# A change to a kernel

A Trainium2 kernel in Tile. Each change is traced through the code before it is run; then its result is given, and at the end why.

## The inputs

From the reference program:

~~~python
D_MODEL = 1024
BATCH = 1
SEQ = 1024
DEPTH = 1
HEAD_DIM = 64
A_GROUPS = 12
A_WIDTH = A_GROUPS * HEAD_DIM
A_CHUNK = 128
B_BLOCKS = 12
B_WIDTH = 768
B_BLOCK_DIM = B_WIDTH // B_BLOCKS
B_CONV = 4
RG_C = 8.0
C_HEADS = 12
C_WIDTH = C_HEADS * HEAD_DIM
C_CONFIGS = ((128, 1), (512, 4), (2048, 16))
ATT_BLOCK = 128
N_BUCKETS = 32
MAX_DISTANCE = 2048
N_BRANCH = 3
D_FF = 2816
FFN_CONV = 3
EPS = 1e-6
NEG_INF = -1e30
IN_COLS = 2 * A_WIDTH + 2 * B_WIDTH + 3 * C_WIDTH + N_BRANCH * D_MODEL
kernel_name = "hybrid_gated_parallel_mixers"
_first_inputs = setup_inputs
~~~

The reference program's inputs, by name, type and shape:

~~~text
x: float32 [1, 1024, 1024]
c: float32 [1, 1024]
w_ada: float32 [1, 1024, 6144]
b_ada: float32 [1, 6144]
norm1: float32 [1, 1024]
w_in: float32 [1, 1024, 8448]
a_ln: float32 [1, 768]
a_ws: float32 [1, 12, 128, 128]
a_bs: float32 [1, 12, 128]
b_conv_w: float32 [1, 4, 768]
b_conv_b: float32 [1, 768]
b_wa: float32 [1, 12, 64, 64]
b_ba: float32 [1, 768]
b_wx: float32 [1, 12, 64, 64]
b_bx: float32 [1, 768]
b_lam: float32 [1, 768]
rel_table: float32 [32, 12]
p_a: float32 [1, 768, 1024]
p_b: float32 [1, 768, 1024]
p_c: float32 [1, 768, 1024]
w_out: float32 [1, 1024, 1024]
norm2: float32 [1, 1024]
f_wgate: float32 [1, 1024, 2816]
f_wup: float32 [1, 1024, 2816]
f_conv_w: float32 [1, 3, 2816]
f_conv_b: float32 [1, 2816]
f_wdown: float32 [1, 2816, 1024]
final_norm: float32 [1024]
~~~

## The kernel

This version passes the check below. Parts that the changes do not touch are left out, as marked.

~~~python
import math
from contextlib import ExitStack
import numpy as np
import concourse.bass as bass
import concourse.tile as tile
from concourse import mybir
from concourse._compat import with_exitstack
from concourse.masks import make_identity
F32 = mybir.dt.float32
F32R = mybir.dt.float32r
BF16 = mybir.dt.bfloat16
AF = mybir.ActivationFunctionType
OP = mybir.AluOpType
PSUM = bass.MemoryType.PSUM
DRAM = bass.MemoryType.DRAM
P = 128
S = 1024
D = 1024
KD = D // P
NT = S // P
HALF = 512
W = 768
KW = W // P
NH = 12
# ... lines 25 to 27 left out
EPS = 1e-6
COL = dict(au=0, av=768, bx=1536, bg=2304, cq=3072, ck=3840, cv=4608, z=5376)
RW = 384
CSPLIT = 4
# ... lines 32 to 41 left out
def shape_constants():
# ... lines 43 to 46 left out
    add = np.zeros((2, RW), np.float32)
    for cfg, (ok, dil) in enumerate(((near, 1), (near | hop, 4))):
        bucket = _t5_bucket(np.maximum(delta, 0) * dil)
        onehot[bucket[ok], cfg, np.arange(RW)[ok]] = 1.0
        add[cfg] = np.where(ok, 0.0, BIG)
    add[1] += np.where(near & hop, -math.log(2.0), 0.0).astype(np.float32)
    return {"k_onehot": onehot, "k_add": np.ascontiguousarray(np.broadcast_to(add[None], (P, 2, RW)))}
def bcast_rows(ap, parts, n):
    return bass.AP(tensor=ap.tensor, offset=ap.offset, ap=[[0, parts], [1, n]])
@with_exitstack
def trunk(ctx: ExitStack, tc: tile.TileContext, I: dict, out: bass.AP, dbg=None):
    nc = tc.nc
    pe, act, dve, pool = nc.tensor, nc.scalar, nc.vector, nc.gpsimd
    for n in ("w_ada", "b_ada", "norm1", "w_in", "a_ln", "a_ws", "a_bs", "b_conv_w", "b_conv_b", "b_wa", "b_ba",
              "b_wx", "b_bx", "b_lam", "p_a", "p_b", "p_c", "w_out", "norm2", "f_wgate", "f_wup", "f_conv_w",
              "f_conv_b", "f_wdown", "x"):
        I[n] = I[n][0]
    x = I["x"]
    const = ctx.enter_context(tc.tile_pool(name="const", bufs=1))
    dram = ctx.enter_context(tc.tile_pool(name="dram", bufs=1, space=DRAM))
    ring = ctx.enter_context(tc.tile_pool(name="ring", bufs=1))
# ... lines 68 to 78 left out
    z_scr = {n: rows_scr(n, KW) for n in ("au", "bx", "bg")}
    qk_scr = {n: [dram.tile(sh, F32, name=f"{n}{h}_scr") for h in range(NH)]
              for n, sh in (("q", [2, 2, HD, S]), ("k", [2, HD, S]))}
    g_scr = rows_scr("g", 3 * KD)
    o_scr = {b: rows_scr(f"o{b}", KW) for b in "abc"}
    x2_scr = rows_scr("x2", NT)
    ff_scr = rows_scr("ff", KF)
    def rstd_of(ms, eps_, pl):
        t = pl.tile([P, 1], F32, name="rstd", tag="rstd", bufs=4)
        pool.tensor_scalar(t, ms, eps_, None, op0=OP.add)
        pool.tensor_tensor(t, t, mhalf[:, :1], op=OP.pow)
        return t
    def split_to(h, l, src, l_eng, h_eng=None):
        if h_eng is dve:
            dve.tensor_copy(h, src)
        else:
            act.activation(h, src, AF.Copy)
        l_eng.tensor_tensor(l, src, h.bitcast(F32), op=OP.subtract)
    def kview(w, c0, n, r0=0, r1=None):
        return w[r0:r1, c0:c0 + n].rearrange("(k p) c -> p k c", p=P)
    def raw_tile(view, shape):
        raw = ring.tile([P] + shape, F32, tag="raw", bufs=4, name="raw")
        nc.sync.dma_start(raw, view)
        return raw
    def ring_split(src, shape, l_eng):
        h = ring.tile([P] + shape, F32R, tag="wh", bufs=8, name="wh")
        l = ring.tile([P] + shape, F32R, tag="wl", bufs=8, name="wl")
        split_to(h, l, src, l_eng)
        return h, l
# ... lines 108 to 154 stand in the diff
            j = 0
            for k in range(4):
                th, tl = tcomb[tn][k]
                for a, b in ((wh, th), (wh, tl), (wl, th)):
# ... lines 159 to 165 stand in the diff
            pass
    def unit_ts(gb, tcomb, views, ot):
        raws = [raw_tile(v, [4, 256]) for v in views]
# ... lines 169 to 176 stand in the diff
                    banks[t2][bk] = gb()
                if outs[t2] is None:
                    outs[t2] = ot()
                for i in range(2):
                    t = 2 * t2 + i
                    sl = slice(t * P, t * P + P)
                    j = 0
                    for k in range(4):
                        th, tl = tcomb[tn][k]
                        wh, wl = wc[k // 2]
                        for a, b in ((th, wh), (th, wl), (tl, wh)):
                            pe.matmul(banks[t2][bk][:, 256 * i:256 * i + 256], a[:, sl], b[:, k % 2, :],
# ... lines 189 to 195 stand in the diff
    def gb1(bk=None):
        return pp.tile([P, HALF], F32, tag="g", bufs=6, name="g")
    def mb1():
# ... lines 199 to 227 stand in the diff
        pool.memset(rows, 0.0)
        r0 = 0
        for n_, ap in parts:
            nc.gpsimd.dma_start(rows[r0:r0 + ap.shape[0]], ap)
            at[n_] = r0
            r0 += ap.shape[0]
        return rows
    def vec(n_):
        return I[n_].rearrange("(k p) -> k p", p=P)
    def taps(n_):
        return I[n_].rearrange("j (k p) -> (j k) p", p=P)
    rows0 = row_block([("b_ada", vec("b_ada")), ("norm1", vec("norm1")), ("norm2", vec("norm2")),
                       ("b_conv_w", taps("b_conv_w")), ("b_conv_b", vec("b_conv_b")), ("b_ba", vec("b_ba")),
                       ("b_bx", vec("b_bx")), ("b_lam", vec("b_lam"))], "rows0")
    rows1 = row_block([("f_conv_w", taps("f_conv_w")), ("f_conv_b", vec("f_conv_b")), ("a_bs", I["a_bs"])], "rows1")
    act.activation(crow, crow, AF.Silu)
    pt = mb1()
    pe.transpose(pt[:, :8], crow, ident[:8, :8])
    cond = const.tile([P, 8], F32, name="cond")
    dve.tensor_copy(cond, pt[:, :8])
    cols = []
    for rows in (rows0, rows1):
        pt = mb1()
        pe.transpose(pt[:, :P], rows, ident)
        col = const.tile([P, P], F32, name=f"cols{len(cols)}")
        dve.tensor_copy(col, pt[:, :P])
        cols.append(col)
# ... lines 255 to 258 left out
    def ada_part(pl, third, q):
        acc = pl.tile([P, 256], F32, tag="adaa", bufs=1, name="adaa")
        col = third * D + 256 * q
        for kh in range(2):
            wt = raw_tile(kview(I["w_ada"], col, 256, 512 * kh, 512 * kh + 512), [4, 256])
            for i in range(4):
                k = 4 * kh + i
                if k == 0:
                    dve.tensor_scalar(acc, wt[:, i], cond[:, k:k + 1], None, op0=OP.mult)
                else:
                    dve.scalar_tensor_tensor(acc, wt[:, i], cond[:, k:k + 1], acc, op0=OP.mult, op1=OP.add)
        return acc
    def ada_cols(pl, dst, third, q):
        acc = ada_part(pl, third, q)
        pt = mb1()
        for j in range(2):
            pe.matmul(pt[:, j:j + 1], acc[:, j * P:(j + 1) * P], ones[:, 0:1], start=True, stop=True)
        dve.tensor_tensor(dst[:, 2 * q:2 * q + 2], pt[:, 0:2], c0("b_ada", 8 * third + 2 * q, 2), op=OP.add)
    def rms(xt, pl, junk):
        ms = pl.tile([P, 1], F32, tag="ms", bufs=4, name="ms")
        act.activation(junk, xt, AF.Square, scale=1.0 / math.sqrt(D), accum_out=ms)
        return rstd_of(ms, EPS, pl)
    mod1 = const.tile([P, 2, 8], F32, name="mod1")
    mod2 = const.tile([P, 2, 8], F32, name="mod2")
    def scale_cols(mod, norm, q):
# ... lines 284 to 301 stand in the diff
        for k in range(1, KD):
            dve.scalar_tensor_tensor(acc, early[third, q, k], cond[:, k:k + 1], acc, op0=OP.mult, op1=OP.add)
        pt = mb1()
# ... lines 305 to 318 stand in the diff
            for i in range(4):
# ... lines 320 to 357 stand in the diff
                    post(m, j + i)
                    continue
                if post:
                    post(m)
                nc.scalar.dma_start(dst[j + i], m.rearrange("p a b -> p (a b)"))
            if between:
                between.pop(0)()
    def func(f, scale=1.0):
        return lambda m: act.activation(m, m, f, scale=scale)
    def project_rows(j):
        cc = [512 * j, 512 * j + 256]
        dsts = [(v_scr, COL["cv"], c, None) if c < W else (av_scr, COL["av"], c - W, AF.Gelu_apprx_tanh) for c in cc]
        views = [kview(I["w_in"], col + c, 256, 512 * kh, 512 * kh + 512)
                 for (_, col, c, _) in dsts for kh in range(2)]
        outs = unit_ts(gb1, tcomb, views, ot2)
        for t2 in range(2):
            for m, (dst, _, c, f) in zip(outs[t2], dsts):
                if f:
                    act.activation(m, m, f)
                for h in range(2):
                    r0 = h * HALF + 2 * t2 * P
                    nc.scalar.dma_start(dst[r0:r0 + 2 * P, c:c + 256].rearrange("(a p) c -> p a c", p=P),
                                        m[:, h].rearrange("p (a c) -> p a c", a=2))
    def bias_tables(pl):
        onehot = pl.tile([NB, 2, RW], F32, name="onehot")
        nc.gpsimd.dma_start(onehot, I["k_onehot"])
        rel = pl.tile([NB, NH], F32, name="rel")
        nc.gpsimd.dma_start(rel, I["rel_table"])
        relx = pl.tile([NB, NH, NB], F32, name="relx")
        dve.tensor_scalar(relx, rel[:, :, None].to_broadcast([NB, NH, NB]), -1.0, None, op0=OP.mult)
        for cfg in range(2):
            addt = pl.tile([P, RW], F32, tag="addt", bufs=2, name="addt")
            nc.gpsimd.dma_start(addt, I["k_add"][:, cfg, :])
            for g in range(3):
# ... lines 392 to 394 left out
                t = pl.tile([P, RW], F32, tag="btab", bufs=2, name="btab")
                dve.tensor_tensor(t, pt[:, :RW], addt, op=OP.add)
                nc.scalar.dma_start(b_scr[cfg * NH + 4 * g:cfg * NH + 4 * g + 4, :]
                                    .rearrange("h (i u) -> (h i) u", u=RW), t)
    def recurrence_consts(rg):
        lam = c0("b_lam", 0, KW)
        sp = rg.tile([P, KW], F32, name="sp")
# ... lines 402 to 405 left out
        dve.tensor_scalar(sp, zz, 0.0, None, op0=OP.max)
        dve.tensor_tensor(zz, zz, lam, op=OP.min)
        act.activation(zz, zz, AF.Exp)
        dve.tensor_scalar(w2, zz, 2.0, None, op0=OP.add)
# ... lines 410 to 412 left out
        dve.tensor_scalar(zz, w2, 2.0 / 19, 2.0 / 17, op0=OP.mult, op1=OP.add)
        for j in range(15, 0, -2):
            dve.tensor_tensor(zz, zz, w2, op=OP.mult)
            dve.tensor_scalar(zz, zz, 2.0 / j, None, op0=OP.add)
        dve.tensor_tensor(zz, zz, w_, op=OP.mult)
        dve.tensor_tensor(sp, sp, zz, op=OP.add)
        spp = rg.tile([P, KW], F32, name="spp")
        spn = rg.tile([P, KW], F32, name="spn")
        dve.tensor_scalar(spp, sp, 8.0, None, op0=OP.mult)
        dve.tensor_scalar(spn, sp, -8.0, None, op0=OP.mult)
        return spp, spn
    def recurrence(rg, ct, spp, spn):
# ... lines 425 to 429 left out
        nc.sync.dma_start(xp[:, 3:], z_scr["bx"][ct])
        bd = rg.tile([P, 2, P], F32, tag="bd", bufs=1, name="bd")
        pool.memset(bd, 0.0)
        for g, wn in enumerate(("b_wa", "b_wx")):
            for b in range(2):
                nc.sync.dma_start(bd[64 * b:64 * b + 64, g, 64 * b:64 * b + 64], I[wn][2 * ct + b])
        xv = rt("xv", "xv")[:, :S]
        dve.tensor_scalar(xv, xp[:, 3:], c0("b_conv_w", 3 * KW + ct), c0("b_conv_b", ct), op0=OP.mult, op1=OP.add)
        for j in range(3):
            dve.scalar_tensor_tensor(xv, xp[:, j:j + S], c0("b_conv_w", j * KW + ct), xv, op0=OP.mult, op1=OP.add)
        rr = rt("rr", "rr")[:, :S]
        ii = rt("ii", "ii")[:, :S]
        for g, (dst, bn) in enumerate(((rr, "b_ba"), (ii, "b_bx"))):
            for h in range(2):
                pt = mb1()
                pe.matmul(pt, bd[:, g, :], xv[:, HALF * h:HALF * h + HALF], start=True, stop=True)
                act.activation(dst[:, HALF * h:HALF * h + HALF], pt, AF.Sigmoid, bias=c0(bn, ct))
        aa = rt("xp", "aa")[:, :S]
        th = rt("th", "th")[:, :S]
        act.activation(aa, rr, AF.Exp, scale=spn[:, ct:ct + 1])
        act.activation(th, rr, AF.Tanh, scale=spp[:, ct:ct + 1])
        dve.tensor_tensor(rr, aa, aa, op=OP.mult)
        dve.scalar_tensor_tensor(th, rr, 1.0, th, op0=OP.add, op1=OP.mult)
# ... lines 453 to 457 left out
        dve.tensor_tensor_scan(hs, aa, xv, 0.0, op0=OP.mult, op1=OP.add)
        gg = rt("rr", "gg")[:, :S]
        nc.sync.dma_start(gg, z_scr["bg"][ct])
        dve.tensor_tensor(gg, gg, hs, op=OP.mult)
        nc.sync.dma_start(o_scr["b"][ct], gg)
    def spatial_gating(sg):
        stats = sg.tile([P, NT, 2], F32, name="stats")
        for t in range(NT):
            row = sg.tile([P, D], F32, tag="vs", bufs=1, name="row")[:, :W]
# ... lines 467 to 472 left out
            rs = rstd_of(mv[:, 1:2], EPS, sg)
            pool.tensor_copy(stats[:, t, 0:1], mv[:, 0:1])
            pool.tensor_copy(stats[:, t, 1:2], rs)
# ... lines 476 to 479 left out
        for ct in range(KW):
            rows = slice(ct * P, ct * P + P)
            wr = sg.tile([P, 2, P], F32, tag="wr", bufs=1, name="wr")
            nc.sync.dma_start(wr, I["a_ws"][2 * ct:2 * ct + 2].rearrange("g t s -> t g s"))
# ... lines 484 to 490 left out
            nc.sync.dma_start(lnb, bcast_rows(I["a_ln"][rows], P, P))
            vs = sg.tile([P, NT, P], F32, tag="vs", bufs=1, name="vs")
            nc.sync.dma_start(vs, av_scr[:, rows].rearrange("(t p) c -> p t c", p=P))
            for t in range(NT):
                dve.tensor_scalar(vs[:, t, :], vs[:, t, :], stats[:, t, 0:1], stats[:, t, 1:2], op0=OP.subtract,
                                  op1=OP.mult)
            dve.tensor_tensor(vs, vs, lnb[:, None, :].to_broadcast([P, NT, P]), op=OP.mult)
            uu = sg.tile([P, S], F32, tag="uu", bufs=1, name="uu")
            nc.sync.dma_start(uu, z_scr["au"][ct])
            sv = sg.tile([P, NT, P], F32, tag="sv", bufs=1, name="sv")
            for i in range(2):
                pt = mb1()
                pe.matmul(pt, wst[:, i, :], vs[:, :, HD * i:HD * i + HD], start=True, stop=True)
                act.activation(sv[:, :, HD * i:HD * i + HD], pt.rearrange("p (n c) -> p n c", c=HD), AF.Identity,
                               bias=c1("a_bs", 2 * ct + i))
            for h in range(2):
                pt = mb1()
                for n in range(4):
                    pe.transpose(pt[:, n * P:(n + 1) * P], sv[:, 4 * h + n, :], ident)
                sl = slice(HALF * h, HALF * h + HALF)
                dve.tensor_tensor(uu[:, sl], uu[:, sl], pt, op=OP.mult)
            nc.sync.dma_start(o_scr["a"][ct], uu)
    g_rows = {2: dram.tile([1, D], F32, name="g1_scr"), 5: dram.tile([1, D], F32, name="g2_scr")}
    def ada_row(pl, third, q, bank):
        row = pl.tile([1, 256], F32, tag="grow", bufs=1, name="grow")
        c = third * D + q * 256
        nc.sync.dma_start(row, I["b_ada"][c:c + 256].rearrange("(o n) -> o n", o=1))
        acc = ada_part(pl, third, q)
        pt = bank()
        pe.matmul(pt[0:1, :256], ones[:, 0:1], acc, start=True, stop=True)
        dve.tensor_tensor(row, row, pt[0:1, :256], op=OP.add)
# ... lines 522 to 528 stand in the diff
        recurrence(rg, 0, spp, spn)
        for j in range(3):
            project_rows(j)
            recurrence(rg, 1 + j, spp, spn)
        project(COL["au"], z_scr["au"], func(AF.Gelu_apprx_tanh))
        recurrence(rg, 4, spp, spn)
        recurrence(rg, 5, spp, spn)
    with tc.tile_pool(name="sg", bufs=1) as sg, tc.tile_pool(name="hl", bufs=1) as hlp:
        def store_heads(name, ix, j, t):
            for i in range(2):
                nc.scalar.dma_start(qk_scr[name][2 * j + i][ix], t[HD * i:HD * i + HD, :])
        def parts(m, scale, eng):
            mf = m.rearrange("p a b -> p (a b)")
            h = hlp.tile([P, S], F32R, tag="hl", bufs=2, name="hl")
            act.activation(h, mf, AF.Copy, scale=scale)
            h = h.bitcast(F32)
            if scale == 1.0:
                eng.tensor_tensor(mf.bitcast(F32R), mf, h, op=OP.subtract)
            else:
                eng.scalar_tensor_tensor(mf.bitcast(F32R), mf, scale, h, op0=OP.mult, op1=OP.subtract)
            return h, mf
        def post_q(m, j):
            for c, src in enumerate(parts(m, -0.125, dve)):
                store_heads("q", (1, c), j, src)
                dst = hlp.tile([P, S], F32, tag="hl", bufs=2, name="hlp")
                act.activation(dst.rearrange("p (t r i) -> p t r i", t=NT, r=4),
                               src.rearrange("p (t i r) -> p t r i", t=NT, r=4), AF.Copy)
                store_heads("q", (0, c), j, dst)
        def post_k(m, j):
            for c, src in enumerate(parts(m, 1.0, pool)):
                store_heads("k", (c,), j, src)
        project(COL["z"], g_scr, func(AF.Sigmoid), j1=4)
        spatial_gating(sg)
        project(COL["cq"], None, post_q)
        project(COL["ck"], None, post_k)
    hd_s = ctx.enter_context(ExitStack())
    hd = hd_s.enter_context(tc.tile_pool(name="hd", bufs=1))
    with tc.tile_pool(name="ad", bufs=1) as ad:
        def late(a):
            third, q = (4, 3, 2)[a // 4], a % 4
            if third == 2:
                ada_row(ad, 2, q, mb1)
            else:
                ada_cols(ad, mod2[:, 4 - third, :], third, q)
        project(COL["z"], g_scr, func(AF.Sigmoid), [lambda a=a: (late(a), late(a + 1)) for a in range(0, 12, 2)], 4, 16)
        for q in range(2):
            scale_cols(mod2, "norm2", q)
    def load_head(h):
        def tl():
            return hd.tile([P, 2, S], F32R, tag="qk", bufs=2, name="qk") if h % 2 == 0 else \
                wk.tile([P, 2, S], F32R, tag="ot", bufs=2, name="qk")
        qq, kk = tl(), tl()
        nc.gpsimd.dma_start(qq, qk_scr["q"][h].rearrange("a c b s -> (c b) a s"))
        for i in range(2):
            nc.gpsimd.dma_start(kk[HD * i:HD * i + HD], qk_scr["k"][h].rearrange("c b s -> b c s"))
        qp, qn, kh, kl = qq[:, 0], qq[:, 1], kk[:, 0], kk[:, 1]
        bt = hd.tile([P, 2, 256], F32, tag="bt", bufs=2, name="bt")
        for cfg in range(2):
            row = b_scr[cfg * NH + h:cfg * NH + h + 1, :]
            for q in range(4):
                if cfg == 0:
                    src = bass.AP(tensor=row.tensor, offset=row.offset + 127 - q, ap=[[RW - 4, 32], [1, 256]])
                else:
                    src = bass.AP(tensor=row.tensor, offset=row.offset + 127 - 32 * q, ap=[[RW - 1, 32], [1, 256]])
                nc.sync.dma_start(bt[32 * q:32 * q + 32, cfg, :], src)
        return qp, qn, kh, kl, bt
    project(COL["z"], g_scr, func(AF.Sigmoid), (), 16, 20)
    head0 = load_head(0)
    project(COL["z"], g_scr, func(AF.Sigmoid), (), 20, 3 * KD)
    x1.close()
    ps1.close()
    ps2 = ctx.enter_context(ExitStack())
    pq = ps2.enter_context(tc.tile_pool(name="ps2", bufs=1, space=PSUM))
    ps2a = ctx.enter_context(ExitStack())
    pqa = ps2a.enter_context(tc.tile_pool(name="ps2a", bufs=1, space=PSUM, side="right"))
    def gbank(name="g"):
        return pq.tile([P, HALF], F32, tag="g", bufs=2, name=name)
    def tbank(name="t"):
        return pq.tile([P, HALF], F32, tag="t", bufs=2, name=name)
    def sbank(name="s"):
        return pqa.tile([P, HALF], F32, tag="s", bufs=2, name=name)
    def obank(name="o"):
        return pqa.tile([P, HALF], F32, tag="o", bufs=2, name=name)
    mp_s = ctx.enter_context(ExitStack())
    mrg = [mp_s.enter_context(tc.tile_pool(name=f"mrg{h}", bufs=1, side="right")) for h in range(2)]
    mp = mp_s.enter_context(tc.tile_pool(name="mp", bufs=1, side="right"))
    merged = [mp.tile([P, S], F32, tag="m", bufs=8, name="m") for _ in range(KD)]
    def oT(h):
        return mrg[h].tile([P, HALF], F32R, tag="oT", bufs=2 * KW, name="oT")
    def load_branch(b, h, ks):
        res = {}
        for k in ks:
            hh, ll = oT(h), oT(h)
            raw = ll.bitcast(F32)
            nc.sync.dma_start(raw, o_scr[b][k][:, HALF * h:HALF * h + HALF])
# ... lines 624 to 626 left out
    MORDER = [(0, 0), (1, 0), (0, 1), (1, 1)] + [(c, h) for c in range(2, 6) for h in range(2)] \
        + [(6, 0), (7, 0), (6, 1), (7, 1)]
    def merge(b, zi, emit, xs, then=None, k0=0, k1=KW, chunk=6):
# ... lines 630 to 632 left out
        def load(co):
            gate = raw_tile(g_scr[zi * KD + co], [S])
# ... lines 635 to 638 left out
        order = [(0, 0), (0, 1), (1, 0), (1, 1)] * (b == "a") + MORDER[4 * (b == "a"):]
        for at_, (co, h) in enumerate(order):
# ... lines 641 to 643 left out
            gate, ws = loaded[co]
# ... lines 645 to 647 left out
            for k in range(n):
                wh, wl = ws[k // g]
                xh, xl = xs[k0 + k, h]
# ... lines 651 to 662 left out
        dve.tensor_tensor(gate, pt, gate, op=OP.mult)
        pool.tensor_tensor(merged[co][:, sl], merged[co][:, sl], gate, op=OP.add)
    def load_values(ap, hp):
        rows = slice(P * hp, P * hp + P)
        v1 = ap.tile([P, NT, P], F32, tag="v1", bufs=2, name="v1")
# ... lines 668 to 674 left out
    def head_steps(ap, h, pairs):
# ... lines 676 to 684 left out
        def logits(s_):
# ... lines 686 to 705 left out
            for cfg, idx, of, n in todo:
                dve.tensor_tensor_reduce(out=pm[:, of:of + n], in0=sb[:, of:of + n], in1=bt[:, cfg, 256 - n:],
                                         scale=1.0, scalar=3e38, op0=OP.add, op1=OP.min,
                                         accum_out=stt[:, cfg, 0, idx:idx + 1])
                act.activation(pm[:, of:of + n], pm[:, of:of + n], AF.Exp, scale=-1.0,
                               bias=stt[:, cfg, 0, idx:idx + 1], accum_out=stt[:, cfg, 1, idx:idx + 1])
# ... lines 712 to 781 left out
        for s_ in range(7):
            yield h + DQ * s_, lambda s_=s_: logits(s_)
        yield h + DQ * 6 + 0.02, factors
        for s_ in range(7):
# ... lines 786 to 799 left out
    with tc.tile_pool(name="att", bufs=1) as ap, tc.manual_schedule(engines={mybir.EngineType.PE}):
        pairs, xlast = {}, {}
        fill = filler()
        steps = [(t, 1, f) for h in range(NH) for t, f in head_steps(ap, h, pairs)]
# ... lines 804 to 806 left out
        for _, _, f in sorted(steps, key=lambda x_: x_[:2]):
            f()
        for _ in fill:
# ... lines 810 to 819 left out
        raw = raw_tile(kview(I["p_c"], 256 * q, 256, CSPLIT * P, W), [KW - CSPLIT, 256])
        pc.append(ring_split(raw, [KW - CSPLIT, 256], (dve, pool)[q % 2]))
    for h in range(2):
        for co in range(KD):
            nc.sync.dma_start(mhl[co][h][1].bitcast(F32), g_scr[2 * KD + co][:, HALF * h:HALF * h + HALF])
    for h in range(2):
        for co in range(KD):
            sl = slice(HALF * h, HALF * h + HALF)
# ... lines 828 to 830 left out
            for k in range(KW - CSPLIT):
                wh, wl = pc[co // 2]
                xh, xl = xlast[CSPLIT + k, h]
                for a_, b_ in ((wh, xh), (wh, xl), (wl, xh)):
# ... lines 835 to 837 left out
            tmp = ring_tmp([HALF])
            dve.tensor_tensor(tmp, pt, ml.bitcast(F32), op=OP.mult)
            dve.tensor_tensor(tmp, merged[co][:, sl], tmp, op=OP.add)
            split_to(mh, ml, tmp, pool)
    mp_s.close()
    xc2p = x2s.enter_context(tc.tile_pool(name="xc2", bufs=1, side="right"))
    xc2 = {n: xc2m for n in mtag}
    xc2.update({n: xc2p for n in ("B11", "B21", "T1")})
    with tc.tile_pool(name="xh", bufs=1, side="right") as xh_:
        gl_s = ctx.enter_context(ExitStack())
        gl = gl_s.enter_context(tc.tile_pool(name="gl", bufs=1))
        g1b = gl.tile([P, D], F32, name="g1b")
        nc.sync.dma_start(g1b, bcast_rows(g_rows[2], P, D))
        tcomb2 = {n: [None] * 4 for n in ("B11", "B21", "B22", "T1", "T2", "T3", "T4")}
        xlow = [None] * KD
        for h in range(2):
            x2 = [gl.tile([P, D], F32, tag="x2", bufs=4, name="x2") for _ in range(4)]
            for i in range(4):
                nc.scalar.dma_start(x2[i], x[(4 * h + i) * P:(4 * h + i + 1) * P, :])
            for c in range(4):
                cs = slice(256 * c, 256 * c + 256)
                ws = []
                for kh in range(2):
                    raw = raw_tile(kview(I["w_out"], 256 * c, 256, 512 * kh, 512 * kh + 512), [4, 256])
                    ws += [ring_split(raw[:, 2 * p:2 * p + 2, :], [2, 256], (dve, pool)[p]) for p in range(2)]
                for i in range(4):
                    pt = gbank("go")
                    j = 0
                    for k in range(KD):
                        wh, wl = ws[k // 2]
                        mh, ml = mhl[k][h]
                        sl = slice(i * P, i * P + P)
                        for a_, b_ in ((mh, wh), (mh, wl), (ml, wh)):
                            pe.matmul(pt[:, :256], a_[:, sl], b_[:, k % 2, :], start=(j == 0), stop=(j == 3 * KD - 1))
                            j += 1
                    tmp = ring_tmp([256])
                    dve.tensor_tensor(tmp, pt[:, :256], g1b[:, cs], op=OP.mult)
                    dve.tensor_tensor(x2[i][:, cs], x2[i][:, cs], tmp, op=OP.add)
            for i in range(4):
                t = 4 * h + i
                nc.scalar.dma_start(x2_scr[t], x2[i])
                rs = rms(x2[i], gl, gl.tile([P, D], BF16, tag="junk", bufs=1, name="junk"))
                dve.tensor_scalar(x2[i], x2[i], rs, None, op0=OP.mult)
            def mod_t(k, dst):
# ... lines 882 to 884 left out
                if k % 2:
                    act.activation(dst, pt, AF.Identity, scale=mod2[:, 0, k:k + 1], bias=mod2[:, 1, k:k + 1])
                else:
                    dve.tensor_scalar(dst, pt, mod2[:, 0, k:k + 1], mod2[:, 1, k:k + 1], op0=OP.mult, op1=OP.add)
            if h == 0:
                for k in range(KD):
                    xlow[k] = xslot(xc2, "B22" if k >= 4 else "T4", F32, "xlow")
                    mod_t(k, xlow[k])
                    block(tcomb2, xc2, "B21" if k >= 4 else "B11", k % 4, xlow[k])
            else:
                b12, b22 = [[xh_.tile([P, HALF], F32, tag="xhi", bufs=8, name="xhi") for _ in range(4)]
                            for _ in range(2)]
                t1 = [xslot(xc2, "T3", F32, "t1") for _ in range(4)]
                t2 = [xslot(xc2, "B22", F32, "t2") for _ in range(4)]
                sub = lambda o_, a_, b_: dve.tensor_tensor(o_, a_, b_, op=OP.subtract)
                for kk in range(4):
                    mod_t(kk, b12[kk])
                    mod_t(kk + 4, b22[kk])
                    sub(t1[kk], b12[kk], xlow[kk])
                    block(tcomb2, xc2, "T1", kk, t1[kk], (dve, pool)[kk % 2])
                    sub(t2[kk], b22[kk], t1[kk])
                for kk in range(4):
                    block(tcomb2, xc2, "T2", kk, t2[kk], (dve, pool)[kk % 2])
                    sub(b12[kk], b22[kk], b12[kk])
                for kk in range(4):
                    block(tcomb2, xc2, "T3", kk, b12[kk], (dve, pool)[kk % 2])
                    sub(t2[kk], t2[kk], xlow[kk + 4])
                for n, src in (("T4", t2), ("B22", b22)):
                    for kk in range(4):
                        block(tcomb2, xc2, n, kk, src[kk], pool)
        gl_s.close()
    ps2.close()
    ps3 = ctx.enter_context(ExitStack())
    p3 = {bk: ps3.enter_context(tc.tile_pool(name=f"ps3{bk}", bufs=1, space=PSUM, side=side))
          for bk, side in (("x", "right"), ("z", "left"))}
    def gb3(bk="z"):
        pl = "x" if bk in "xy" else "z"
        return p3[pl].tile([P, HALF], F32, tag="g", bufs=4, name="g3")
    g2p = ctx.enter_context(tc.tile_pool(name="g2p", bufs=1))
    g2b = g2p.tile([P, D], F32, name="g2b")
    with tc.tile_pool(name="ff", bufs=1) as ff:
        for f0 in range(0, KF, 2):
            gp = [ff.tile([P, S + 2], F32, tag="gp", bufs=3, name="gp") for _ in range(2)]
# ... lines 928 to 936 stand in the diff
                    next(unit)
                    next(unit)
            run(gate)
            ys = []
            for i in range(2):
                y = ff.tile([P, S], F32, tag="y", bufs=2, name="y")
                ft = f0 + i
                dve.tensor_scalar(y, gp[i][:, 2:], c1("f_conv_w", 2 * KF + ft), c1("f_conv_b", ft), op0=OP.mult,
                                  op1=OP.add)
                for j in range(2):
                    dve.scalar_tensor_tensor(y, gp[i][:, j:j + S], c1("f_conv_w", j * KF + ft), y, op0=OP.mult,
                                             op1=OP.add)
                act.activation(y, y, AF.Gelu_apprx_tanh)
                ys.append(y)
            run(upper)
            for i in range(2):
                uf = up[i].rearrange("p a b -> p (a b)")
                dve.tensor_tensor(uf, uf, ys[i], op=OP.mult)
                nc.scalar.dma_start(ff_scr[f0 + i], uf)
            if f0 < 8:
                ada_row(ff, 5, f0 // 2, gb3)
        nc.sync.dma_start(g2b, bcast_rows(g_rows[5], P, D))
    ps3.close()
    p4 = ctx.enter_context(tc.tile_pool(name="ps4", bufs=1, space=PSUM))
    dn = ctx.enter_context(tc.tile_pool(name="dn", bufs=1))
    accs = [dn.tile([P, D], F32, tag="acc", bufs=NT, name="acc") for _ in range(NT)]
    lo, hi = slice(0, HALF), slice(HALF, D)
# ... lines 964 to 966 left out
    def dn_load(f, n):
        fr, wr = [[None, None] for _ in range(n)], [[None, None] for _ in range(n)]
        for half, s_ in enumerate((lo, hi)):
            for i in range(n):
                r = xslot(xc2, ("B11", "B21")[half], F32, "fr")
                nc.sync.dma_start(r, ff_scr[f + i][:, s_])
                fr[i][half] = r
                w = xslot(xc2, ("T1", "T2")[half], F32, "wr")
                nc.sync.dma_start(w, I["f_wdown"][(f + i) * P:(f + i + 1) * P, s_])
                (dve, pool)[i % 2].tensor_tensor(w, w, g2b[:, s_], op=OP.mult)
                wr[i][half] = w
        return fr, wr
    def t_split(src, l_eng):
        h, l = xslot(xc2, "T3", name="th"), xslot(xc2, "T4", name="tl")
        split_to(h, l, src, l_eng)
        return h, l
    def tblocks(fr):
        b = []
        for kk in range(2):
            b.append((fr[kk][0], fr[kk][1], fr[kk + 2][0], fr[kk + 2][1]))
        yield "B11", [t_split(x_[0], pool) for x_ in b]
        yield "B21", [t_split(x_[2], pool) for x_ in b]
        def tmp():
            return xslot(xc2, "B22", F32, "tt")
        t1 = [tmp() for _ in b]
        for t, x_ in zip(t1, b):
            dve.tensor_tensor(t, x_[1], x_[0], op=OP.subtract)
        yield "T1", [t_split(t, pool) for t in t1]
        t2 = [tmp() for _ in b]
        for t, u, x_ in zip(t2, t1, b):
            dve.tensor_tensor(t, x_[3], u, op=OP.subtract)
        yield "T2", [t_split(t, pool) for t in t2]
        yield "B22", [t_split(x_[3], pool) for x_ in b]
        t3 = [tmp() for _ in b]
        for t, x_ in zip(t3, b):
            dve.tensor_tensor(t, x_[3], x_[1], op=OP.subtract)
        yield "T3", [t_split(t, pool) for t in t3]
        t4 = [tmp() for _ in b]
        for t, u, x_ in zip(t4, t2, b):
            dve.tensor_tensor(t, x_[2], u, op=OP.subtract)
        yield "T4n", [t_split(t, pool) for t in t4]
    def wblocks(wr):
        b = []
        for kk in range(2):
            b.append((wr[kk][0], wr[kk + 2][0], wr[kk][1], wr[kk + 2][1]))
        sp = lambda s, e: ring_split(s, [HALF], e)
        yield [sp(x_[0], pool) for x_ in b]
        yield [sp(x_[1], pool) for x_ in b]
        def tmp():
            return ring.tile([P, HALF], F32, tag="raw", bufs=4, name="wt")
        s1 = [tmp() for _ in b]
        for t, x_ in zip(s1, b):
            pool.tensor_tensor(t, x_[2], x_[3], op=OP.add)
        yield [sp(t, dve) for t in s1]
        s2 = [tmp() for _ in b]
        for t, u, x_ in zip(s2, s1, b):
            pool.tensor_tensor(t, u, x_[0], op=OP.subtract)
        yield [sp(t, dve) for t in s2]
        s4 = [tmp() for _ in b]
        for t, u, x_ in zip(s4, s2, b):
            dve.tensor_tensor(t, x_[1], u, op=OP.subtract)
        yield [sp(t, dve) for t in s4]
        s3 = [tmp() for _ in b]
        for t, x_ in zip(s3, b):
            pool.tensor_tensor(t, x_[0], x_[2], op=OP.subtract)
        yield [sp(t, dve) for t in s3]
        yield [sp(x_[3], dve) for x_ in b]
    STEPS = (("x", 0, lo), ("y", 0, lo), ("z", 4, hi), ("x", 4, lo), ("z", 4, lo), ("x", 4, hi), ("x", 0, hi))
    def xb():
        return p4.tile([P, HALF], F32, tag="x", bufs=4, name="xb")
    def zb():
        return p4.tile([P, HALF], F32, tag="z", bufs=4, name="zb")
    CH = KF // 4
    for ch in range(CH):
# ... lines 1041 to 1043 left out
        banks = {}
        for (tn, ts_), ws, (bk, dt, dsl) in zip(tblocks(fr), wblocks(wr), STEPS):
# ... lines 1046 to 1061 left out
    fnb = ring.tile([P, D], F32, tag="raw", bufs=4, name="fnb")
    nc.sync.dma_start(fnb, bcast_rows(I["final_norm"], P, D))
    for t in range(NT):
        for dh, dsl in enumerate((lo, hi)):
# ... lines 1066 to 1068 left out
            for f_, w_ in zip(fs, wl_):
                th, tl = f_[t // 4]
                wh, wl = w_[dh]
# ... lines 1072 to 1077 left out
        rs = rms(accs[t], dn, xc2p.tile([P, D], BF16, tag="T1", bufs=8, name="junk"))
# ... lines 1079 to 1098 left out
~~~

## The check

Each version is built for the chip and then run in the instruction-level simulator with its race detector on. The run must end, and the outputs must be finite and agree with the reference within bounds. A version can fail by a data race, a semaphore race, a deadlock, NaN or inf, wrong values, a read of memory that it has not written, or a refusal by the build. The simulator fills memory that was never written with NaN and refuses most reads of bytes that still belong to an earlier tile. Tile gives a tile its slot at its first write; tiles of one tag take their slots in the order in which the code first writes them, while other ready work may be reordered; a deadlock over slots is found when the kernel is built.

## Change 1, to the kernel above

~~~diff
--- before.py
+++ after.py
@@ -108,47 +108,44 @@
     def ring_tmp(shape):
         return ring.tile([P] + shape, F32, tag="st", bufs=3, name="st")
     def weight_combos(a11, a12, a21, a22, shape, engs=(pool, dve, pool, dve), l_engs=(dve, pool)):
+        src = {"A11": a11, "A12": a12, "A22": a22}
+        formed = {"S1": (a21, OP.add, a22), "S2": ("S1", OP.subtract, a11), "S3": (a11, OP.subtract, a21),
+                  "S4": (a12, OP.subtract, "S2")}
         j = [0]
-        def sp(src):
+        def get(name):
+            if name not in src:
+                x_, op, y_ = formed[name]
+                s_ = src[name] = ring_tmp(shape)
+                engs[int(name[1]) - 1].tensor_tensor(s_, src.get(x_) if isinstance(x_, str) else x_,
+                                                     src.get(y_) if isinstance(y_, str) else y_, op=op)
             j[0] += 1
-            return ring_split(src, shape, l_engs[j[0] % len(l_engs)])
-        yield "A11", sp(a11)
-        yield "A12", sp(a12)
-        s1 = ring_tmp(shape)
-        engs[0].tensor_tensor(s1, a21, a22, op=OP.add)
-        yield "S1", sp(s1)
-        s2 = ring_tmp(shape)
-        engs[1].tensor_tensor(s2, s1, a11, op=OP.subtract)
-        yield "S2", sp(s2)
-        s3 = ring_tmp(shape)
-        engs[2].tensor_tensor(s3, a11, a21, op=OP.subtract)
-        yield "S3", sp(s3)
-        yield "A22", sp(a22)
-        s4 = ring_tmp(shape)
-        engs[3].tensor_tensor(s4, a12, s2, op=OP.subtract)
-        yield "S4", sp(s4)
+            return ring_split(src[name], shape, l_engs[j[0] % len(l_engs)])
+        return get
     ORDER = (("A11", "B11", "x"), ("A12", "B21", "y"), ("S1", "T1", "z"), ("S2", "T2", "x"), ("S3", "T3", "x"),
              ("A22", "T4", "w"), ("S4", "B22", "z"))
-    def unit_evac(step, banks, m0, m1):
-        if step == 0:
+    EARLY_ORDER = (ORDER[0], ORDER[2], ORDER[1]) + ORDER[3:]
+    def unit_evac(wn, banks, m0, m1):
+        if wn == "A11":
             act.activation(m0[0], banks["x"], AF.Copy)
-        elif step == 1:
+        elif wn == "A12":
             dve.tensor_tensor(m0[0], banks["y"], m0[0], op=OP.add)
-        elif step == 3:
+        elif wn == "S2":
             act.activation(m0[1], banks["x"], AF.Copy)
-        elif step == 4:
+        elif wn == "S3":
             act.activation(m1[0], banks["x"], AF.Copy)
             dve.tensor_tensor(m1[1], banks["z"], m1[0], op=OP.add)
-        elif step == 5:
+        elif wn == "A22":
             dve.tensor_tensor(m1[0], m1[0], banks["w"], op=OP.subtract)
-        elif step == 6:
+        elif wn == "S4":
             dve.tensor_tensor(m0[1], banks["z"], m0[1], op=OP.add)
-    def unit_ws(gb, tcomb, v0, v1, m0, m1):
-        r0 = raw_tile(v0, [KD, P])
-        r1 = raw_tile(v1, [KD, P])
+    def unit_raw(v0, v1):
+        return raw_tile(v0, [KD, P]), raw_tile(v1, [KD, P])
+    def unit_ws(gb, tcomb, raws, m0, m1, order=ORDER):
+        r0, r1 = raws
         banks = {}
-        wc = weight_combos(r0[:, :4, :], r0[:, 4:, :], r1[:, :4, :], r1[:, 4:, :], [4, P])
-        for step, ((wn, (wh, wl)), (_, tn, bk)) in enumerate(zip(wc, ORDER)):
+        get = weight_combos(r0[:, :4, :], r0[:, 4:, :], r1[:, :4, :], r1[:, 4:, :], [4, P])
+        for wn, tn, bk in order:
+            wh, wl = get(wn)
             fresh = bk not in banks
             if fresh:
                 banks[bk] = gb(bk)
@@ -159,7 +156,7 @@
                     pe.matmul(banks[bk], a[:, k, :], b, start=(fresh and j == 0), stop=(j == 11),
                               skip_group_check=True)
                     j += 1
-            unit_evac(step, banks, m0, m1)
+            unit_evac(wn, banks, m0, m1)
             yield
     def run(unit):
         for _ in unit:
@@ -169,8 +166,8 @@
         parts = [weight_combos(*[r[:, 2 * p:2 * p + 2, :] for r in raws], [2, 256]) for p in range(2)]
         banks = [{}, {}]
         outs = [None, None]
-        for step, (_, tn, bk) in enumerate(ORDER):
-            wc = [next(g)[1] for g in parts]
+        for wn, tn, bk in ORDER:
+            wc = [g(wn) for g in parts]
             for t2 in range(2):
                 fresh = bk not in banks[t2]
                 if fresh:
@@ -189,7 +186,7 @@
                                       start=(fresh and i == 0 and j == 0), stop=(j == 11), skip_group_check=True)
                             j += 1
                 m0, m1 = outs[t2]
-                unit_evac(step, banks[t2], (m0[:, 0], m0[:, 1]), (m1[:, 0], m1[:, 1]))
+                unit_evac(wn, banks[t2], (m0[:, 0], m0[:, 1]), (m1[:, 0], m1[:, 1]))
         return outs
     ps1 = ctx.enter_context(ExitStack())
     pp = ps1.enter_context(tc.tile_pool(name="ps1", bufs=1, space=PSUM))
@@ -199,29 +196,37 @@
         return pp.tile([P, HALF], F32, tag="m", bufs=2, name="m")
     x1 = ctx.enter_context(ExitStack())
     xc = {n: x1.enter_context(tc.tile_pool(name=f"xc1{n}", bufs=1, side="right"))
-          for n in ("B11", "B21", "T1", "B22", "T4", "T3", "T2")}
+          for n in ("B11", "B21", "T1", "B22", "T4", "T3")}
+    wk_s = ctx.enter_context(ExitStack())
+    wk = wk_s.enter_context(tc.tile_pool(name="wk", bufs=1))
+    def ot2():
+        t = wk.tile([P, 2, 2, HALF], F32, tag="ot", bufs=2, name="ot")
+        return t[:, 0], t[:, 1]
     def xslot(pl, tag, dt=F32R, name="xs"):
         return (pl[tag] if isinstance(pl, dict) else pl).tile([P, HALF], dt, tag=tag, bufs=8, name=name)
     st = ctx.enter_context(ExitStack())
     init = st.enter_context(tc.tile_pool(name="init", bufs=1))
     crow = init.tile([8, P], F32, name="crow")
     nc.scalar.dma_start(crow, I["c"].rearrange("o (k p) -> (o k) p", p=P))
+    xh_s = ctx.enter_context(ExitStack())
+    xh = xh_s.enter_context(tc.tile_pool(name="xh", bufs=1, side="right"))
     early = {}
-    xr = {}
-    for q, third, tag in ((0, 1, "T2"), (0, 0, "T3"), (1, 1, "B22"), (1, 0, "T1")):
-        if tag == "B22":
-            xr = {(k, 0): xslot(xc, "T4", F32, "xr") for k in range(KD)}
-        if True:
+    def load_early(q):
+        for third, tag in ((1, "T3"), (0, "B22")):
             for k in range(KD):
                 w = xslot(xc, tag, F32, "adaw")
                 c = third * D + q * HALF
                 nc.sync.dma_start(w, I["w_ada"][k * P:(k + 1) * P, c:c + HALF])
                 early[third, q, k] = w
+    load_early(0)
     xts = []
     for t in range(NT):
-        xt = init.tile([P, D], F32, tag="xt", bufs=8, name="xt")
+        xt = (init if t < 4 else xh).tile([P, D], F32, tag="xt", bufs=4, name="xt")
         nc.sync.dma_start(xt, x[t * P:(t + 1) * P, :])
         xts.append(xt)
+    first = [unit_raw(kview(I["w_in"], COL["bx"] + j * P, P), kview(I["w_in"], COL["bx"] + (j + 1) * P, P))
+             for j in (0, 2)]
+    load_early(1)
     at = {}
     def row_block(parts, name):
         rows = init.tile([P, P], F32, name=name)
@@ -284,18 +289,14 @@
         sl = slice(4 * q, 4 * q + 4)
         dve.scalar_tensor_tensor(mod[:, 0, sl], mod[:, 0, sl], 1.0, c0(norm, 4 * q, 4), op0=OP.add, op1=OP.mult)
     tcomb = {n: [None] * 4 for n in ("B11", "B21", "B22", "T1", "T2", "T3", "T4")}
-    def block(tco, pl, name, kk, src, l_eng=pool, h_eng=None):
-        h, l = xslot(pl, name), xslot(pl, name)
+    def block(tco, pl, name, kk, src, l_eng=pool, h_eng=None, pair=False):
+        if pair:
+            hl = pl[name].tile([P, 2, HALF], F32R, tag=name, bufs=4, name="xs")
+            h, l = hl[:, 0], hl[:, 1]
+        else:
+            h, l = xslot(pl, name), xslot(pl, name)
         split_to(h, l, src, l_eng, h_eng)
         tco[name][kk] = (h, l)
-    def token_combos(tco, pl, kk, b11, b12, b21, b22, steps=("T1", "T2", "T3", "T4"), eng=None):
-        e = eng or dve
-        t1, t2, t3, t4 = [ring_tmp([HALF]) for _ in range(4)]
-        e.tensor_tensor(t1, b12, b11, op=OP.subtract)
-        e.tensor_tensor(t2, b22, t1, op=OP.subtract)
-        e.tensor_tensor(t3, b22, b12, op=OP.subtract)
-        e.tensor_tensor(t4, t2, b21, op=OP.subtract)
-        return dict(T1=t1, T2=t2, T3=t3, T4=t4)
     def early_cols(dst, third, q):
         acc = ring_tmp([HALF])
         dve.tensor_scalar(acc, early[third, q, 0], cond[:, 0:1], None, op0=OP.mult)
@@ -305,14 +306,24 @@
         for j in range(4):
             pe.matmul(pt[:, j:j + 1], acc[:, j * P:(j + 1) * P], ones[:, 0:1], start=True, stop=True)
         dve.tensor_tensor(dst[:, 4 * q:4 * q + 4], pt[:, 0:4], c0("b_ada", 8 * third + 4 * q, 4), op=OP.add)
-    for q in range(2):
+    def early_mod(q):
         early_cols(mod1[:, 0, :], 1, q)
         early_cols(mod1[:, 1, :], 0, q)
         scale_cols(mod1, "norm1", q)
+    def modulate(eng, dst, src, k):
+        if eng is act:
+            act.activation(dst, src, AF.Identity, scale=mod1[:, 0, k:k + 1], bias=mod1[:, 1, k:k + 1])
+        else:
+            eng.tensor_scalar(dst, src, mod1[:, 0, k:k + 1], mod1[:, 1, k:k + 1], op0=OP.mult, op1=OP.add)
+    early_mod(0)
+    xr = {}
+    for k in range(0, KD, 2):
+        pair = xc["T4"].tile([P, 2, HALF], F32, tag="T4", bufs=4, name="xr")
+        xr[k, 0], xr[k + 1, 0] = pair[:, 0], pair[:, 1]
     for h in range(2):
         for i in range(4):
             t = 4 * h + i
-            rs = rms(xts[t], init, init.tile([P, D], BF16, tag="junk", bufs=2, name="junk"))
+            rs = rms(xts[t], init, init.tile([P, D], BF16, tag="junk", bufs=1, name="junk"))
             dve.tensor_scalar(xts[t], xts[t], rs, None, op0=OP.mult)
         for k in range(KD):
             pt = gb1()
@@ -320,38 +331,64 @@
                 pe.transpose(pt[:, i * P:(i + 1) * P], xts[4 * h + i][:, k * P:(k + 1) * P], ident)
             if h:
                 if k % 2 == 0:
-                    pair = init.tile([P, 2, HALF], F32, tag="xt", bufs=8, name="xr1")
+                    pair = init.tile([P, 2, HALF], F32, tag="xt", bufs=4, name="xr1")
                 xr[k, h] = pair[:, k % 2]
-            if k % 2 and h:
-                act.activation(xr[k, h], pt, AF.Identity, scale=mod1[:, 0, k:k + 1], bias=mod1[:, 1, k:k + 1])
+            if k >= 4:
+                act.activation(xr[k, h], pt, AF.Copy)
+                continue
+            modulate(act if k % 2 else dve, xr[k, h], pt, k)
+            if h == 0:
+                block(tcomb, xc, "B11", k, xr[k, 0], (dve, pool)[k % 2])
             else:
-                dve.tensor_scalar(xr[k, h], pt, mod1[:, 0, k:k + 1], mod1[:, 1, k:k + 1], op0=OP.mult, op1=OP.add)
-            if h == 0:
-                block(tcomb, xc, "B21" if k >= 4 else "B11", k % 4, xr[k, 0], (dve, pool)[k % 2])
+                t1 = ring_tmp([HALF])
+                dve.tensor_tensor(t1, xr[k, 1], xr[k, 0], op=OP.subtract)
+                block(tcomb, xc, "T1", k, t1, (dve, pool)[k % 2])
+    xh_s.close()
+    xc["T2"] = x1.enter_context(tc.tile_pool(name="xc1T2", bufs=1, side="right"))
+    ms_ = [ot2(), ot2()]
+    units = [unit_ws(gb1, tcomb, r, (m0[:, 0], m0[:, 1]), (m1[:, 0], m1[:, 1]), EARLY_ORDER)
+             for r, (m0, m1) in zip(first, ms_)]
+    for _ in range(2):
+        for u in units:
+            next(u)
+    early_mod(1)
+    b11, b12 = [[xr[k, h] for k in range(4)] for h in range(2)]
+    b21, b22 = [[xr[k, h] for k in range(4, KD)] for h in range(2)]
     for kk in range(4):
-        b11, b12, b21, b22 = xr[kk, 0], xr[kk, 1], xr[kk + 4, 0], xr[kk + 4, 1]
-        t1 = ring_tmp([HALF])
-        dve.tensor_tensor(t1, b12, b11, op=OP.subtract)
-        block(tcomb, xc, "T1", kk, t1, (pool, dve)[kk % 2])
-        block(tcomb, xc, "B22", kk, b22, pool)
-        dve.tensor_tensor(b12, b22, b12, op=OP.subtract)
-        dve.tensor_tensor(b22, b12, b11, op=OP.add)
-        block(tcomb, xc, "T2", kk, b22, dve)
-        t4 = ring_tmp([HALF])
-        dve.tensor_tensor(t4, b22, b21, op=OP.subtract)
-        block(tcomb, xc, "T3", kk, b12, dve, dve)
-        block(tcomb, xc, "T4", kk, t4, pool)
+        modulate(dve, b21[kk], b21[kk], kk + 4)
+        block(tcomb, xc, "B21", kk, b21[kk], (pool, dve)[kk % 2])
+    for u in units:
+        next(u)
+    for kk in range(4):
+        modulate(act if kk % 2 else dve, b22[kk], b22[kk], kk + 4)
+        dve.tensor_tensor(b12[kk], b22[kk], b12[kk], op=OP.subtract)
+        t2 = ring_tmp([HALF])
+        dve.tensor_tensor(t2, b12[kk], b11[kk], op=OP.add)
+        block(tcomb, xc, "T2", kk, t2, (pool, dve)[kk % 2])
+        dve.tensor_tensor(b21[kk], t2, b21[kk], op=OP.subtract)
+    for u in units:
+        next(u)
+    for kk in range(4):
+        block(tcomb, xc, "T3", kk, b12[kk], (pool, dve)[kk % 2])
+    for u in units:
+        next(u)
+    for kk in range(4):
+        block(tcomb, xc, "T4", kk, b21[kk], (pool, dve)[kk % 2], pair=True)
+    for u in units:
+        next(u)
+    for kk in range(4):
+        block(tcomb, xc, "B22", kk, b22[kk], (pool, dve)[kk % 2])
+    for u in units:
+        run(u)
     st.close()
-    wk_s = ctx.enter_context(ExitStack())
-    wk = wk_s.enter_context(tc.tile_pool(name="wk", bufs=1))
-    def ot2():
-        t = wk.tile([P, 2, 2, HALF], F32, tag="ot", bufs=2, name="ot")
-        return t[:, 0], t[:, 1]
+    for j, mm in enumerate(ms_):
+        for i, m in enumerate(mm):
+            nc.scalar.dma_start(z_scr["bx"][2 * j + i], m.rearrange("p a b -> p (a b)"))
     def project(col, dst, post, between=(), j0=0, j1=KW):
         between = list(between)
         for j in range(j0, j1, 2):
             m0, m1 = ot2()
-            run(unit_ws(gb1, tcomb, kview(I["w_in"], col + j * P, P), kview(I["w_in"], col + (j + 1) * P, P),
+            run(unit_ws(gb1, tcomb, unit_raw(kview(I["w_in"], col + j * P, P), kview(I["w_in"], col + (j + 1) * P, P)),
                         (m0[:, 0], m0[:, 1]), (m1[:, 0], m1[:, 1])))
             for i, m in enumerate((m0, m1)):
                 if dst is None:
@@ -522,7 +559,7 @@
         nc.sync.dma_start(g_rows[third][:, q * 256:q * 256 + 256], row)
     with tc.tile_pool(name="bt", bufs=1) as btp:
         bias_tables(btp)
-        project(COL["bx"], z_scr["bx"], None)
+        project(COL["bx"], z_scr["bx"], None, (), 4)
     project(COL["bg"], z_scr["bg"], func(AF.Gelu_apprx_tanh))
     with tc.tile_pool(name="rg", bufs=1) as rg:
         spp, spn = recurrence_consts(rg)
@@ -928,9 +965,9 @@
             for g in gp:
                 pool.memset(g[:, :2], 0.0)
             up = [ff.tile([P, 2, HALF], F32, tag="up", bufs=3, name="up") for _ in range(2)]
-            gate = unit_ws(gb3, tcomb2, kview(I["f_wgate"], f0 * P, P), kview(I["f_wgate"], (f0 + 1) * P, P),
+            gate = unit_ws(gb3, tcomb2, unit_raw(kview(I["f_wgate"], f0 * P, P), kview(I["f_wgate"], (f0 + 1) * P, P)),
                            *[(g[:, 2:2 + HALF], g[:, 2 + HALF:]) for g in gp])
-            upper = unit_ws(gb3, tcomb2, kview(I["f_wup"], f0 * P, P), kview(I["f_wup"], (f0 + 1) * P, P),
+            upper = unit_ws(gb3, tcomb2, unit_raw(kview(I["f_wup"], f0 * P, P), kview(I["f_wup"], (f0 + 1) * P, P)),
                             *[(u[:, 0], u[:, 1]) for u in up])
             if f0 == 0:
                 for unit in (gate, upper):
~~~

### Trace

1. The hunks, in order.
 - `weight_combos`: from a generator to a closure `get(name)`; tags "st" (3 slots), "wh"/"wl" (8).
 - `ORDER`, new `EARLY_ORDER` (S1 before A12); `unit_evac` keyed by name.
 - `unit_ws` takes already loaded raws; `unit_raw` makes two "raw" tiles (4 slots); `unit_ts` uses `get`.
 - Pools: the "T2" pool opens later, "wk" earlier, new right-side pool "xh"; `load_early(q)` uses tags T3 and B22.
 - "xt": 4 slots in `init`, 4 in `xh`; raws for two units are loaded early; "junk" goes to 1 buffer.
 - `block` gains `pair`; `token_combos` is removed.
 - `early_mod`, `modulate`; `xr[k, 0]` become four pair tiles of tag "T4", `bufs=4`; xr1 pairs take init "xt".
 - Token blocks are interleaved with two units; `project` for "bx" starts at 4; FFN calls use `unit_raw`.

2. `weight_combos`. Does lookup by name keep the values? S2 is `("S1", subtract, a11)`, with `src.get("S1")` set by an earlier step in both orders; S4 reads `src["S2"]`. `engs[int(name[1]) - 1]` gives indices 0 to 3 as before, and `j` still advances once per split. Values are kept.

3. PSUM. Each unit opens x at A11, z at S1, y at A12, w at A22. Two units hold 4 "g" banks after two steps and 6 after A12; each y is released by `dve.tensor_tensor(m0[0], banks["y"], ...)`, so the two w take those. The peak is 6 against `bufs=6`. Start flags: x starts at A11 and S2, S3 accumulate on it; z starts at S1, is read at S3 as S1 alone, and S4 adds later. The evacuations between are ordered by tracked dependencies. `early_mod(1)` uses `mb1`, tag "m". No trouble here.

4. "st" slots. u0.S1 and u1.S1 hold two slots; the accs of `early_mod(1)` and the four t2 pass through the third one after another. S2 of u0 takes that one and frees u0.S1; S2 of u1 takes the freed slot and frees u1.S1; S3 of each unit passes through the remaining one; S4 follows. Three suffice with slots drawn from those free, and `unit_ts` already needs such drawing (two S1, two S2, two S3 with S2 held to S4).

5. "raw" slots. `first` makes 4 tiles, all kept until S4; no other raw tile is written before both units are run out. Next, `load_early(1)` reuses the 8 T3 and 8 B22 slots after `early_mod(0)` has read them; the four raws stand before it on the sync queue, so they do not wait behind it. Closed.

6. Pools and space. Left: wk adds 2 × 8 KiB, init loses 4 × 4 KiB and 2 KiB. Right: xh is 4 × 4 KiB, and T2, 8 × 2 KiB, comes only after `xh_s.close()`. There is no growth. Opening order is last in, first out on each side (wk below init; xh above the xc pools). The xr1 pairs take the xt slots of t = 0..3, whose last readers are the h = 0 transposes; those do not need the pairs.

7. Token algebra. T1 = b12 − b11 with modulated k < 4. Then `b12 := b22 - b12` is T3, `t2 = T3 + b11` is T2, `b21 := t2 - b21` is T4. Columns 4 to 7 of mod1 come from `early_mod(1)`, before `modulate(..., kk + 4)`. The PSUM copies for k ≥ 4 run on ScalarE, which the Trainium skill's PSUM page lists as a reader. Formulas are right. One fact matters below: the T4 source stays in `b21[kk]`, that is `xr[kk + 4, 0]`, whereas the removed lines built it in a `ring_tmp`.

8. Tag "T4" slots. Pool `xc["T4"]` gets two kinds of tile, both [P, 2, HALF], 4096 bytes per partition, `bufs=4`:
 `pair = xc["T4"].tile([P, 2, HALF], F32, tag="T4", bufs=4, name="xr")` for k = 0, 2, 4, 6, called p0 to p3; and `hl = pl[name].tile([P, 2, HALF], F32R, tag=name, bufs=4, name="xs")` for kk = 0..3, called H0 to H3.
 p0 holds b11[0], b11[1]; p1 holds b11[2], b11[3]; p2 holds b21[0], b21[1]; p3 holds b21[2], b21[3]. All four slots are full after the h = 0 loop.
 Is there a free slot at each H first write, `act.activation(h, src, AF.Copy)`?
 - kk = 0: the last reads of p0 and p1 are the adds forming t2. Two slots are free; H0 takes one.
 - kk = 1: H1 takes the other.
 - After both splits, p2 has no later reader and its slot is released.
 - kk = 2: H2 takes p2's slot. Its source b21[2] is in p3.
 - kk = 3: its source b21[3] is `xr[7, 0]`, the second half of p3. H0, H1, H2 and p3 hold the four slots.

9. Can any of those four be released before H3 is written? p3 is read by `split_to(h, l, src, l_eng)` of kk = 3 itself: the copy into h and the subtract into l. Its release depends on both, and the copy cannot go until H3 has a slot. H0, H1, H2 are in `tcomb["T4"]` and are read by the A22 step of the two units, where `next(u)` comes after the whole kk loop; further, `project(COL["bx"], ..., 4)` and later calls read them on through `tcomb`. Even the units' A22 matmuls accumulate over k = 0..3 and need H3. The slot for H3 therefore waits on p3, and p3 waits on an instruction that writes H3: a cycle.

10. Could another order escape it? Tiles of one tag are first written in code order, so H3 comes last, with H0 to H2 live. Even with another order among the H, four H tiles must be alive together while a pair still holds the last source. `block(..., pair=True)` makes no fifth slot, since both calls give `bufs=4`, and the tag is not used elsewhere in these lines. The cycle holds on every schedule.

11. Remaining places. T3 and B22 blocks read sources in init pairs (b12, b22) and write xc slots freed by `early_mod(1)`; T2 writes its own new pool. The bx store writes `z_scr["bx"][0..3]`, while `project` from 4 writes 4 and 5: all six are covered. FFN calls wrap the same loads in `unit_raw`, now before either unit runs.

12. Weighing. Algebra, banks, "st" and "raw" counts and space all hold. The one fault is certain: H3 asks for a T4 slot while its own source occupies the last one. Such a slot cycle is found while the kernel is built, before any value is computed. The forecast is a deadlock.

Verdict before the run: it deadlocks (chance of passing: 4 in 100).

### Result

The version deadlocked.

~~~text
DeadlockException: Deadlock detected!
Tile xs_876 (needed by I-877, InstActivation from kernel.py::95) is waiting for a slot of tag 'T4' of pool 'xc1T4' (bufs=4); all of that tag's slots are held by xr_373, xs_867, xs_870, xs_873.
Tile raw_1439 (needed by I-1440, InstDMACopy from kernel.py::101) is waiting for a slot of tag 'raw' (without tag= or offset=, a tile's tag is its name) of pool 'ring' (bufs=4); all of that tag's slots are held by raw_1159, raw_1161, raw_1299, raw_1301.
Tile ot_1019 (needed by I-1041, InstActivation from kernel.py::129) is waiting for a slot of tag 'ot' (without tag= or offset=, a tile's tag is its name) of pool 'wk' (bufs=2); all of that tag's slots are held by ot_574, ot_575.
Tile st_1275 (needed by I-1276, InstTensorTensor from kernel.py::119) is waiting for a slot of tag 'st' (without tag= or offset=, a tile's tag is its name) of pool 'ring' (bufs=3); all of that tag's slots are held by st_1199, st_1218, st_1237.
Tile wh_1201 (needed by I-1203, InstActivation from kernel.py::95) is waiting for a slot of tag 'wh' (without tag= or offset=, a tile's tag is its name) of pool 'ring' (bufs=8); all of that tag's slots are held by wh_1081, wh_1100, wh_1118, wh_1138, wh_1163, wh_1181, wh_879, wh_897.
Tile g_1167 (needed by I-1168, InstMatmult from kernel.py::156) is waiting for a slot of tag 'g' (without tag= or offset=, a tile's tag is its name) of pool 'ps1' (bufs=6); all of that tag's slots are held by g_1028, g_1046, g_1066, g_1122, g_883, g_901.
Tile bd_2605 (needed by I-2606, InstMemset from kernel.py::469) is waiting for a slot of tag 'bd' (without tag= or offset=, a tile's tag is its name) of pool 'rg' (bufs=1); all of that tag's slots are held by bd_2111.
If the tiles on a line above must be live at the same time, raise bufs= for their tag or give some of them another tag.
  line 1132, in kernel: with tile.TileContext(nc, schedule_with_timeline_sim=True) as tc:
~~~

## Trying a fix

Steps 8 and 9 found it: xs_876 is H3, its copy I-877 waits on 'T4' (bufs=4), held by xr_373 (p3) and xs_867, xs_870, xs_873 (H0 to H2). The last source needs room outside 'T4'; `b12[kk]` is dead once its T3 block is split.

~~~diff
--- before.py
+++ after.py
@@ -371,8 +371,9 @@
     for kk in range(4):
         block(tcomb, xc, "T3", kk, b12[kk], (pool, dve)[kk % 2])
+        dve.tensor_copy(b12[kk], b21[kk])
     for u in units:
         next(u)
     for kk in range(4):
-        block(tcomb, xc, "T4", kk, b21[kk], (pool, dve)[kk % 2], pair=True)
+        block(tcomb, xc, "T4", kk, b12[kk], (pool, dve)[kk % 2], pair=True)
     for u in units:
         next(u)
~~~

The copies are the last reads of p2 and p3, and they need no new slot, so all four T4 slots can pass to H0 to H3. Each copy waits for the T3 split that reads the same bytes. Space is unchanged and an fp32 copy keeps the values. The other lines of the message look like followers of I-877; a fault hidden behind it, in slots or values of the early units, is the remaining risk. Chance of passing: 86 in 100.

The patched version passed the check.

The run confirms the cure for the check; the patched version was not run on a chip. It adds four VectorE copies and makes each T4 split wait for the T3 split of the same `kk`. By the printed code, a copy for kk = 3 alone would also empty the last pair, since the split of kk = 2 is its only other late reader; no run tested that.

## Why change 1 failed

The rule is that a tile waits while all slots of its tag are held, as the message states, and a slot comes free only after its tile's last use. Before the change the T4 source stood in `t4 = ring_tmp([HALF])`, so forming it was the last read of `xr[kk + 4, 0]`, and no split of T4 read a tile of its own tag. The message's lines on the other tags likely follow from the first.

On a chip. The build stops while the instructions are being ordered, so no program exists and nothing reaches a chip.

The trace in hindsight. Steps 8 and 9 decided it. Step 5 is inexact in "all kept until S4": only each unit's `r0` is read at S4, for a12, while `r1` is last read at A22; the count of four slots is unchanged. The patched version passed, which settles that the slots counted in steps 3 to 5 suffice once the T4 wait is gone.

To carry over. When new tiles reuse the slots of a tag whose older tiles are their own sources, count the slots at the last tile's first write, with its source still live.
